# A change to a kernel

A Trainium2 kernel in raw Bass. Each change is traced through the code before it is run; then its result is given, and at the end why.

## The inputs

From the reference program:

~~~python
D_MODEL = 1024
BATCH = 1
SEQ = 256
DEPTH = 2
HEAD_DIM = 64
H_A = 4
H_B = 4
H_C = 8
D_MIX = (H_A + H_B + H_C) * HEAD_DIM
IDX_HEADS = 8
IDX_DIM = 64
TOPK_MAX = 256
DILATIONS = ((128, 1), (512, 4), (2048, 16))
Q_BLOCK = 128
D_FF = 2816
N_MOD = 9
IN_COLS = 3 * D_MIX + IDX_HEADS * IDX_DIM + IDX_DIM + IDX_HEADS
EPS = 1e-6
kernel_name = 'hybrid_dsa_stickbreak_dilated_macaron_adaln'
_drawn_inputs = setup_inputs
def setup_inputs(seed: int = 0) -> dict:
    key = jax.random.key(seed)
    ks = jax.random.split(key, 24)
    f32 = jnp.float32
    L, D = DEPTH, D_MODEL
    def nrm(k, shape, scale):
        return jax.random.normal(k, shape, f32) * scale
    def gain(k, shape):
        return 1.0 + 0.05 * jax.random.normal(k, shape, f32)
    return {
        'x': nrm(ks[0], (BATCH, SEQ, D), 1.0),
        'c': nrm(ks[1], (BATCH, D), 1.0),
        'w_ada': nrm(ks[2], (L, D, N_MOD * D), 0.5 * D ** -0.5),
        'b_ada': nrm(ks[3], (L, N_MOD * D), 0.02),
        'norm_ffn1': gain(ks[4], (L, D)),
        'w_gate1': nrm(ks[5], (L, D, D_FF), D ** -0.5),
        'w_up1': nrm(ks[6], (L, D, D_FF), D ** -0.5),
        'w_down1': nrm(ks[7], (L, D_FF, D), D_FF ** -0.5),
        'norm_mix': gain(ks[8], (L, D)),
        'w_in': nrm(ks[9], (L, D, IN_COLS), D ** -0.5),
        'qn_a': gain(ks[10], (L, HEAD_DIM)),
        'kn_a': gain(ks[11], (L, HEAD_DIM)),
        'qn_c': gain(ks[12], (L, HEAD_DIM)),
        'kn_c': gain(ks[13], (L, HEAD_DIM)),
        'g_out': gain(ks[14], (L, D_MIX)),
        'w_out': nrm(ks[15], (L, D_MIX, D), D_MIX ** -0.5),
        'norm_ffn2': gain(ks[16], (L, D)),
        'w_gate2': nrm(ks[17], (L, D, D_FF), D ** -0.5),
        'w_up2': nrm(ks[18], (L, D, D_FF), D ** -0.5),
        'w_down2': nrm(ks[19], (L, D_FF, D), D_FF ** -0.5),
    }
def setup_inputs(seed=0):
    import zlib
    import numpy as np
    out = dict(_drawn_inputs(seed))
    spreads = {}
    factors = {'norm_ffn1': 3.479,
     'qn_a': 6.543,
     'kn_a': 7.548,
     'qn_c': 5.5,
     'kn_c': 6.939,
     'norm_ffn2': 4.286}
    for name, (base, spread) in spreads.items():
        noise = np.random.default_rng([zlib.crc32(name.encode()), seed]).standard_normal(out[name].shape)
        drawn = base * np.exp(spread * noise) if base else spread * noise
        out[name] = jnp.asarray(drawn.astype(out[name].dtype))
    for name, factor in factors.items():
        out[name] = (out[name] * factor).astype(out[name].dtype)
    return out
~~~

## The kernel

This version passes the check below. Parts that the changes do not touch are left out, as marked.

~~~python
from contextlib import ExitStack
import numpy as np
import concourse.bass as bass
from concourse import mybir
F32 = mybir.dt.float32
F32R = mybir.dt.float32r
BF16 = mybir.dt.bfloat16
I32 = mybir.dt.int32
ALU = mybir.AluOpType
ACT = mybir.ActivationFunctionType
AX_X = mybir.AxisListType.X
P = 128
# ... lines 13 to 19 left out
NSLOT = 3
# ... lines 21 to 26 left out
def build(nc, x, c, w_ada, b_ada, norm_ffn1, w_gate1, w_up1, w_down1, norm_mix, w_in, qn_a, kn_a, qn_c, kn_c,
          g_out, w_out, norm_ffn2, w_gate2, w_up2, w_down2, out):
    _, S, D = x.shape
# ... lines 30 to 32 left out
    TT = S // P
# ... lines 34 to 46 left out
    U_FFN = (0, NF + NC // NSLOT + len(OUT_CHUNKS) // NSLOT)
    U_IN = NF
    U_OUT = NF + NC // NSLOT
# ... lines 50 to 66 left out
    with ctx:
# ... lines 68 to 71 left out
        raws = sb("raw", [P, NSLOT, 8 * CW])
        raw = [raws[:, k, :] for k in range(NSLOT)]
        whi = [sb(f"whi{k}", [P, 8 * CW], F32R) for k in range(NSLOT)]
        wlo = [sb(f"wlo{k}", [P, 8 * CW], F32R) for k in range(NSLOT)]
# ... lines 76 to 157 left out
        raw_full = [sem(f"raw_full{k}") for k in range(NSLOT)]
        hi_full = [sem(f"hi_full{k}") for k in range(NSLOT)]
        split_done = [sem(f"split_done{k}") for k in range(NSLOT)]
# ... lines 161 to 226 left out
        pT_ready = sem("pT_ready")
        pv_done = sem("pv_done")
        o_read = sem("o_read")
# ... lines 230 to 236 left out
        SOFT = ["C00", "C01", "C10", "C11", "A0", "A1"]
        TRS = [(s, b) for s in SOFT for b in range(int(s[-1]) + 1)]
        PVS = ["C00", "C01", "C10", "B0", "C11", "B1", "A0", "A1"]
# ... lines 240 to 246 left out
        TR_BANK = [PS[7] if tr in (("C11", 1), ("A1", 0)) else TRB for tr in TRS]
        PV_BANK = [PS[2] if job in ("B0", "B1", "A1") else PVB for job in PVS]
# ... lines 249 to 264 left out
        def nth(l, per_layer, n):
            return l * per_layer + n
# ... lines 267 to 277 left out
        Y_PARTS = [("C", 0), ("C", 1), ("AB", 0), ("AB", 1)]
        Y_COLS = {"C": (4, 8), "AB": (0, 4)}
        @block.sync
        def _(sp):
# ... lines 282 to 315 left out
            for l in range(L):
                ffn(l, U_FFN[0], v_gate, v_up, v_down, 0, 1)
                k_in = l * KT
                for n, (kind, part) in enumerate(CHUNKS):
                    w = HD + H_I if kind == "ki" else CW
                    col = at[kind] + part * CW
                    if n == QA - 1:
                        for m in (QA - 1, QA):
                            sp.wait_ge(split_done[m % NSLOT], turn(l, U_IN + m // NSLOT) + 1)
                    fill(n % NSLOT, turn(l, U_IN + n // NSLOT), chunk_cols(raw[n % NSLOT], w),
# ... lines 326 to 329 left out
                for n, (k0, nk) in enumerate(OUT_CHUNKS):
                    fill(n % NSLOT, turn(l, U_OUT + n // NSLOT),
                         raw[n % NSLOT][:, 0:nk * D].rearrange("p (k n) -> p k n", k=nk), v_out[:, bass.ds(l * KT + k0, nk), :])
# ... lines 333 to 370 left out
        def _(act):
# ... lines 372 to 428 left out
            def mix_split(l, n):
                slot = n % NSLOT
# ... lines 431 to 435 left out
                split_hi(slot, turn(l, U_IN + n // NSLOT), pieces)
# ... lines 437 to 482 left out
            def copy_pT(l, job, *blocks):
                for b in blocks:
                    n = TRS.index((job, b))
                    act.wait_ge(tr_done, nth(l, len(TRS), n + 1))
                    act.activation(pT[:, n % 3, :, :], TR_BANK[n][:, :].rearrange("p (h t) -> p h t", h=GRP), ACT.Copy).then_inc(pT_ready, 1)
# ... lines 488 to 495 left out
            def y_squares(l, t, group, read):
                a, b = ((0, 256), (256, 512), (512, 1024))[group]
                act.wait_ge(o_read, nth(l, len(PVS), PVS.index(read) + 1))
# ... lines 499 to 505 left out
            def y_high(l, part, t):
                a, b = Y_COLS[part]
                tok = slice(t * P, (t + 1) * P)
                act.wait_ge(y_f, nth(l, 4, Y_PARTS.index((part, t)) + 1))
                act.activation(hhi[:, a:b, tok], hTf[:, a:b, tok], ACT.Copy).then_inc(y_hi, 1)
            def out_first(l, k):
                split_hi(k, turn(l, U_OUT), [(whi[k][:, 0:D], raw[k][:, 0:D])])
            def stick_exps(l):
                for j in range(3):
                    act.wait_ge(zc_ready, nth(l, 3, j + 1))
                    part = z1 if j == 2 else z0[:, 2 * j:2 * j + 2, :]
                    act.activation(part, part, ACT.Exp).then_inc(a_ready, 1)
            def copy_row(m):
                act.wait_ge(row_done, DOTTED.index(m) + 1)
                if m in (6, 3):
                    act.sem_inc(ada_used[m % 2], 1)
                act.activation(pre_row(m), PRE_ROWS[DOTTED.index(m) % 2][0:1, 0:CW], ACT.Copy).then_inc(row_read, 1)
            def first_high(p):
                act.wait_ge(first_h, p + 1)
                act.activation(hhi[:, 2 * p:2 * p + 2, :], hTf[:, 2 * p:2 * p + 2, :], ACT.Copy).then_inc(first_hi, 1)
            act.wait_ge(tables, 1)
            act.preload_act_table_set("natural_log_exp_and_others")
            act.wait_ge(x_in, 16)
            for t in range(TT):
                act.activation(xn[:, t, :], xs[:, t, :], ACT.Square, accum_out=ss[:, t, 0:1])
                root(t)
            act.preload_act_table(ACT.Silu)
            copy_row(0)
            for t in range(TT):
                for half in range(2):
                    act.wait_ge(tp_done, 2 * t + half + 1)
                    act.activation(hTf[:, 4 * half:4 * half + 4, t * P:(t + 1) * P], TPB[t][half][:, :].rearrange("p (k s) -> p k s", k=4),
                                   ACT.Copy).then_inc(raw_h, 1)
            copy_row(4)
            copy_row(5)
            first_high(0)
            first_high(1)
            copy_row(6)
            copy_row(3)
            first_high(2)
            split_hi(0, 0)
            copy_row(7)
            first_high(3)
            act.sem_inc(hhi_ready, 2)
            act.sem_inc(hTf_ready, 4)
            split_hi(1, 0)
            for l in range(L):
                if l > 0:
                    boundary(l, 0, nth(l, NB * TT, 0))
                ffn(l, 0, U_IN)
                boundary(l, 1, nth(l, NB * TT, TT))
                for n in range(NC + 1):
                    if n >= 2 and n - 2 in NORMED:
                        inv_rms(l, n - 2)
                    if n == NC:
                        out_first(l, 0)
                        out_first(l, 1)
                    if n >= 1:
                        evacuate(l, n - 1)
                    if n + 2 < NC:
                        mix_split(l, n + 2)
                    if n in (4, 5, 6):
                        rel_relu(l, n - 4)
                    if n == 8:
                        exps(l, "C00")
                    if n == 9:
                        exps(l, "C01")
                    if n == 10:
                        copy_pT(l, "C00", 0)
                        softplus_log(l, 0)
                    if n == 11:
                        copy_pT(l, "C01", 0)
                        softplus_log(l, 1)
                    if n == 12:
                        copy_pT(l, "C01", 1)
                    if n == 13:
                        exps(l, "C10")
                    if n == 14:
                        copy_pT(l, "C10", 0)
                        exps(l, "C11")
                exps(l, "A0")
                stick_exps(l)
                copy_pT(l, "C11", 0, 1)
                y_squares(l, 0, 2, "C10")
                exps(l, "A1")
                copy_pT(l, "A0", 0)
                y_squares(l, 1, 2, "C11")
                y_root(2, 3)
                copy_pT(l, "A1", 0, 1)
# ... lines 595 to 607 stand in the diff
                    split_hi(k, turn(l, U_OUT + 1), [(whi[k][:, 0:nk * D], raw[k][:, 0:nk * D])])
                for k in range(2):
                    act.wait_ge(out_done, nth(l, len(OUT_CHUNKS) - 1, NSLOT + k + 1))
                    split_hi(k, turn(l, U_FFN[1]))
                boundary(l, 2, nth(l, NB * TT, 2 * TT))
                ffn(l, 1, U_LAYER if l + 1 < L else None)
        @block.vector
        def _(dve):
            for k in range(NSLOT):
                dve.sem_inc(split_done[k], 1)
            dve.memset(zero16[:, :], 0.0)
            dve.memset(ones[:, :], 1.0)
            dve.memset(heads1[:, :], 0.0)
            dve.memset(eps[:, :], EPS)
            dve.drain()
            for k in range(2):
                dve.memset(heads1[k * HD:(k + 1) * HD, k * HD:(k + 1) * HD], 1.0)
            dve.sem_inc(x_ready, TT)
            dve.wait_ge(iotas, 3)
            dve.tensor_scalar(ident[:, :], upper_i, 0.0, None, ALU.is_equal)
            dve.tensor_scalar(upper[:, :], upper_i, 0.0, None, ALU.is_ge).then_inc(tables, 1)
            dve.tensor_scalar(strictT[:, :], strict_i, 0.0, NEG, ALU.is_le, ALU.mult)
            dve.tensor_scalar(dm4, disti, DILATIONS[1][1] - 1, None, ALU.bitwise_and)
            dve.tensor_scalar(dm16, disti, DILATIONS[2][1] - 1, None, ALU.bitwise_and)
            dve.tensor_copy(distf, disti)
            dve.drain()
            dve.tensor_scalar(ge0, distf, 0.0, None, ALU.is_ge)
            dve.tensor_scalar(causal[:, :], distf, 0.0, NEG, ALU.is_lt, ALU.mult)
            dve.tensor_scalar(tmpf, dm4, 0.0, None, ALU.is_equal)
            dve.tensor_scalar(maskC, dm16, 0.0, None, ALU.is_equal)
            dve.drain()
            dve.tensor_tensor(tmpf, tmpf, maskC, ALU.add)
            dve.drain()
            dve.scalar_tensor_tensor(tmpf, distf, float(DILATIONS[0][0]), tmpf, ALU.is_le, ALU.add)
            dve.drain()
            dve.tensor_tensor(tmpf, tmpf, ge0, ALU.mult)
            dve.drain()
            dve.tensor_scalar(maskC, tmpf, 0.0, NEG, ALU.is_equal, ALU.mult)
            for m in (2, 3):
                dve.drain()
                dve.tensor_scalar(ge0, tmpf, float(m), float(np.log(m)), ALU.is_equal, ALU.mult)
                dve.drain()
                dve.tensor_tensor(maskC, maskC, ge0, ALU.add)
            def alibi(which):
                s_a, s_c = slopes()
                if which == 0:
                    for h in range(H_A):
                        dve.scalar_tensor_tensor(aliA[:, h, :], distf, -s_a[h], causal[:, :], ALU.mult, ALU.add)
                else:
                    for h in range(H_C):
                        dve.scalar_tensor_tensor(aliC[:, h, :], distf, -s_c[h], maskC, ALU.mult, ALU.add)
            def late_tables():
                dve.wait_ge(cols_done, 1)
                dve.tensor_copy(cols[:, :, :, :], PS[0][:, 0:L * KT * 13].rearrange("p (l k m) -> p l k m", l=L, k=KT))
                dve.drain()
            def weigh_rows(sums, chunks):
                for k in range(KT):
                    if k == 0:
                        dve.tensor_scalar(sums, chunks[:, :, k, :], cT[:, 0:1], None, ALU.mult)
                    else:
                        last = dve.scalar_tensor_tensor(sums, chunks[:, :, k, :], cT[:, k:k + 1], sums, ALU.mult, ALU.add)
                    if k < KT - 1:
                        dve.drain()
                last.then_inc(acc_ready, 1)
            def weigh_chunk(m):
                dve.wait_ge(pre_full[m], 16)
                weigh_rows(pre_acc[m], pre_ada[m].unsqueeze(1))
                if m == 1:
                    dve.drain().then_inc(pre_used, 1)
            def first_pair(p):
                ks = slice(2 * p, 2 * p + 2)
                both = lambda a: a.rearrange("p (m k) -> p m k", m=2)
                dve.wait_ge(sums_done, p + 1)
                dve.tensor_tensor(both(modAB[:, :])[:, :, ks], both(PRE_SUMS[p][:, 0:4]), biasL[:, 0:2, ks], ALU.add)
                dve.drain()
                dve.scalar_tensor_tensor(modA[:, ks], modA[:, ks], 1.0, colL[:, ks, N_MOD], ALU.add, ALU.mult)
                dve.drain()
                dve.wait_ge(raw_h, 2 * TT)
                for k in (2 * p, 2 * p + 1):
                    last = dve.tensor_scalar(hTf[:, k, :], hTf[:, k, :], modA[:, k:k + 1], modB[:, k:k + 1], ALU.mult, op1=ALU.add)
# ... lines 688 to 729 left out
            def y_refine(l, part):
                a, b = (2, 3) if part == "C" else (0, 2)
                cuts = ((512, 1024, 2),) if part == "C" else ((0, 256, 0), (256, 512, 1))
                v, r, q, s = (w[:, :, a:b] for w in (var, rs, tn, ss))
                dve.wait_ge(y_rs, nth(l, 2, 1 if part == "C" else 2))
# ... lines 735 to 745 left out
            def y_gain(l, part):
                a, b = Y_COLS[part]
                for t in range(TT):
                    dve.wait_ge(y_tp, nth(l, 4, Y_PARTS.index((part, t)) + 1))
                    dve.tensor_tensor(hTf[:, a:b, t * P:(t + 1) * P], TPB[t][1 if part == "C" else 0][:, :].rearrange("p (k s) -> p k s", k=4),
                                      colL[:, a:b, 12].unsqueeze(2).to_broadcast([P, 4, P]), ALU.mult).then_inc(y_f, 1)
# ... lines 752 to 841 left out
            def mix_split(l, n):
                slot = n % NSLOT
# ... lines 844 to 847 left out
                split_lo(slot, turn(l, U_IN + n // NSLOT), pieces)
            def out_first(l, k):
                split_lo(k, turn(l, U_OUT), [(wlo[k][:, 0:D], raw[k][:, 0:D], whi[k][:, 0:D])])
# ... lines 851 to 889 left out
            def logits(l, job):
# ... lines 891 to 896 left out
                if j >= 3:
                    dve.wait_ge(tr_done, nth(l, len(TRS), TRS.index((SOFT[j - 3], int(SOFT[j - 3][-1]))) + 1))
# ... lines 899 to 910 left out
            def read_out(l, job):
                t = int(job[-1])
                off = {"A": 0, "B": H_A * HD}.get(job[0], (H_A + H_B) * HD + (int(job[1]) * GRP * HD if job[0] == "C" else 0))
# ... lines 914 to 918 left out
                dve.wait_ge(pv_done, nth(l, len(PVS), PVS.index(job) + 1))
                dst = xn[:, t, off:off + GRP * HD]
                src = PV_BANK[PVS.index(job)][:, 0:GRP * HD]
                if job[0] == "B":
                    dve.tensor_copy(dst, src).then_inc(o_read, 1)
                else:
                    dve.tensor_tensor(dst.rearrange("p (h d) -> p h d", h=GRP), src.rearrange("p (h d) -> p h d", h=GRP),
                                      rsm[:, j, :].unsqueeze(2).to_broadcast([P, GRP, HD]), ALU.mult).then_inc(o_read, 1)
# ... lines 927 to 956 left out
            first_pair(1)
            weigh_chunk(2)
            first_pair(2)
            split_lo(0, 0)
            first_pair(3)
            dve.sem_inc(hi_dve, 2)
            dve.sem_inc(h_ready, 4)
            dve.sem_inc(mods_ready, 1)
            dve.wait_ge(gains_in, 8 * 16)
            dve.tensor_copy(qkgL[:, :], qkg[:, 0, :])
            for l in range(L):
                if l > 0:
                    boundary(l, 0, turn(l, U_FFN[0]))
                else:
                    split_lo(1, turn(l, U_FFN[0]))
                ffn(l, 0, U_IN)
                boundary(l, 1, turn(l, U_IN))
                for n in range(NC + 1):
                    if n >= 2 and n - 2 in NORMED:
                        head_norm(l, n - 2)
                    if l == 0 and n in (0, 1):
                        alibi(n)
                    if n + 2 < NC:
                        mix_split(l, n + 2)
                    if n == 0:
                        open_gate(l, 1)
                    if n == 2:
                        off = 6 * KT
                        read_modc(MODC_PRE + nth(l, MODC_L, 2), modc[:, off:off + KT], PS[6][:, 0:KT]).then_inc(modc_read, 1)
                    if n in (1, 2):
                        weigh_mid(l, n - 1)
                    if n == 5:
                        off = (AHEAD + 2 * WF1) * CT
                        read_modc(MODC_PRE + nth(l, MODC_L, 4), modc[:, off:off + 2 * CT], PS[5][:, 0:2 * CT])
                    if n == 4:
                        dve.wait_ge(modc_done, MODC_PRE + nth(l, MODC_L, 3))
                        dve.tensor_copy(wi[:, :, :], PVB[:, 8:8 + TT * H_I].rearrange("p (t h) -> p t h", t=TT))
                        dve.drain()
                    if n == 4:
                        weigh(l, 0)
                        take_top(0, TOPK // 16)
                    if n == 5:
                        weigh(l, 1)
                        take_top(0, TOPK // 16)
                        select(0)
                    if n == 6:
                        weigh(l, 2)
                        take_top(1, TOPK // 64)
                    if n == 7:
                        logits(l, "C00")
                        take_top(1, TOPK // 32)
                    if n == 8:
                        logits(l, "C01")
                    if n == 9:
                        stick_logits(l, 0)
                        take_top(1, TOPK // 32)
                    if n == 10:
                        stick_logits(l, 1)
                        take_top(1, TOPK // 64)
                    if n == 11:
                        read_out(l, "C00")
                        softplus(l, 0)
                        take_top(1, TOPK // 32)
                        select(1)
                    if n == 12:
                        softplus(l, 1)
                        logits(l, "C10")
                    if n == 13:
                        read_out(l, "C01")
                        logits(l, "C11")
                    if n == 14:
                        weigh_mid(l, 2)
                        logits(l, "A0")
                        minus_cum(l)
                        out_first(l, 0)
                        out_first(l, 1)
                        read_out(l, "C10")
                logits(l, "A1")
                read_out(l, "B0")
                read_out(l, "C11")
# ... lines 1037 to 1044 stand in the diff
                for n in range(NSLOT, len(OUT_CHUNKS)):
                    if n == NSLOT + 1:
                        y_gain(l, "AB")
                        y_low(l, "AB")
                    k = n % NSLOT
                    nk = OUT_CHUNKS[n][1]
                    split_lo(k, turn(l, U_OUT + 1), [(wlo[k][:, 0:nk * D], raw[k][:, 0:nk * D], whi[k][:, 0:nk * D])])
                split_lo(0, turn(l, U_FFN[1]))
                weigh_mid(l, 3)
                residual(l, 1)
                boundary(l, 2, turn(l, U_FFN[1]))
                ffn(l, 1, U_LAYER if l + 1 < L else None)
        @block.tensor
        def _(pe):
            pe.wait_ge(tables, 1)
            pe.wait_ge(rows_in, 5 * 16)
            for l in range(L):
                for k in range(KT):
                    o = (l * KT + k) * 13
                    last = pe.transpose(PS[0][:, o:o + 13], rows[:, l, k * P:(k + 1) * P], ident[0:13, 0:13])
            last.then_inc(cols_done, 1)
            def three(ps, l_hi, l_lo, r_hi, r_lo, first, last):
                pe.matmul(ps, l_hi, r_hi, start=first, stop=False)
                pe.matmul(ps, l_hi, r_lo, start=False, stop=False)
                return pe.matmul(ps, l_lo, r_hi, start=False, stop=last)
            def sum_ada(ready, slots, bank, at_=0, sums=acc):
                pe.wait_ge(acc_ready, ready)
                for slot in slots:
                    for j in range(CT):
                        last = pe.matmul(bank[:, at_:at_ + 1], sums[:, slot, j * P:(j + 1) * P], ones[:, 0:1], start=True, stop=True)
                        at_ += 1
                return last
            def dot_chunk(m):
                pe.wait_ge(pre_full[m], 16)
                n = DOTTED.index(m)
                if n >= 2:
                    pe.wait_ge(row_read, n - 1)
                for k in range(KT):
                    last = pe.matmul(PRE_ROWS[n % 2][0:1, 0:CW], cT[:, k:k + 1], pre_ada[m][:, k, :], start=k == 0, stop=k == KT - 1)
                last.then_inc(row_done, 1)
            def turn_row(m):
                p = m % 4
                pe.wait_ge(row_read, DOTTED.index(m) + 1)
                for j in range(CT):
                    at_ = m // 4 * 2 + j
                    last = pe.matmul(PRE_SUMS[p][:, at_:at_ + 1], pre_row(m)[:, j * P:(j + 1) * P], ones[0:1, 0:1], start=True, stop=True)
                return last
            def gate_pair(p):
                pe.wait_ge(first_hi, p + 1)
                if p == 0:
                    pe.wait_ge(split_done[0], 2)
                wh, wl = chunk_cols(whi[0]), chunk_cols(wlo[0])
                for low in (False, True):
                    if low:
                        pe.wait_ge(first_lo, p + 1)
                    for ft in range(2):
                        for k in (2 * p, 2 * p + 1):
                            ps, cut = (GB, SB_)[ft][:, 0:S], slice(ft * P, (ft + 1) * P)
                            if low:
                                last = pe.matmul(ps, wh[:, k, cut], hlo[:, k, :], start=False, stop=k == KT - 1)
                            else:
                                pe.matmul(ps, wh[:, k, cut], hhi[:, k, :], start=k == 0, stop=False)
                                pe.matmul(ps, wl[:, k, cut], hhi[:, k, :], start=False, stop=False)
                return last
            def sum_held(ready, at_, count, bank):
                pe.wait_ge(acc_ready, ready)
                for j in range(count):
                    last = pe.matmul(bank[:, j:j + 1], held[:, at_ + j * P:at_ + (j + 1) * P], ones[:, 0:1], start=True, stop=True)
                last.then_inc(modc_done, 1)
            def spread_gate(l, n, *halves):
                pe.wait_ge(acc_ready, nth(l, ACC_L, ACC_PRE + (2, WF1, WF1 + MID + OWN)[n]))
                for half in halves:
                    at_ = GATE_HELD[n] + half * HALF
                    last = pe.matmul(GATES[n][half][:, :], ones[:, :], held[:, at_:at_ + HALF], start=True, stop=True)
                if halves[-1] == 1:
                    last.then_inc(gate_done, 1)
            def keep_running(bank, count):
                for _ in range(count):
                    pe.matmul(bank[:, :], zero16[:, :], zero16[:, :].unsqueeze(1).to_broadcast([P, HALF // P, P]), start=True, stop=True)
            def turn_first():
# ... lines 1125 to 1147 left out
            def turn_y(l, part):
                a, b = Y_COLS[part]
                for t in range(TT):
                    pe.wait_ge(y_xn, nth(l, 4, Y_PARTS.index((part, t)) + 1))
                    for k in range(a, b):
                        last = pe.transpose(TPB[t][1 if part == "C" else 0][:, (k - a) * P:(k - a + 1) * P], xn[:, t, k * P:(k + 1) * P], ident[:, :])
                    last.then_inc(y_tp, 1)
# ... lines 1155 to 1237 left out
            def project(l, n):
                kind, part = CHUNKS[n]
                slot = n % NSLOT
# ... lines 1241 to 1244 left out
                if n > 1:
                    pe.wait_ge(split_done[slot], turn(l, U_IN + n // NSLOT) + 2)
# ... lines 1247 to 1330 left out
            def turn_probs(l, job, *blocks):
# ... lines 1332 to 1334 left out
                for b in blocks:
                    n = TRS.index((job, b))
                    if last_in_bank(TR_BANK, n):
                        pe.wait_ge(pT_ready, nth(l, len(TRS), last_in_bank(TR_BANK, n)))
# ... lines 1339 to 1343 left out
            def values(l, job):
                t = int(job[-1])
                n = PVS.index(job)
# ... lines 1347 to 1350 left out
                else:
                    pe.wait_ge(pT_ready, nth(l, len(TRS), TRS.index((job, t)) + 1))
                    off = 0 if job[0] == "A" else (H_A + H_B) * HD + int(job[1]) * GRP * HD
                    probs = lambda b, h: pT[:, TRS.index((job, b)) % 3, h, :]
                if last_in_bank(PV_BANK, n):
                    pe.wait_ge(o_read, nth(l, len(PVS), last_in_bank(PV_BANK, n)))
# ... lines 1357 to 1361 left out
            def out_block(n, t, close=False):
                k0, nk = OUT_CHUNKS[n]
                slot = n % NSLOT
                tok = slice(t * P, (t + 1) * P)
                for k in range(nk):
                    for half in range(2):
                        w = slice(k * D + half * HALF, k * D + (half + 1) * HALF)
                        ends = close and k == nk - 1
                        last = three(DB[2 * t + half][:, :], hhi[:, k0 + k, tok], hlo[:, k0 + k, tok], whi[slot][:, w], wlo[slot][:, w], False, ends)
                        if ends:
                            last.then_inc(d_done, 1)
                return last
            pe.wait_ge(silu_c, 1)
            dot_chunk(0)
            turn_first()
            dot_chunk(4)
            turn_row(0)
            turn_row(4).then_inc(sums_done, 1)
            dot_chunk(5)
            pe.wait_ge(raw_h, 2 * TT)
            sum_ada(1, [0], PRE_SUMS[1], 0, pre_acc[1])
            turn_row(5).then_inc(sums_done, 1)
            dot_chunk(6)
            dot_chunk(3)
            sum_ada(2, [0], PRE_SUMS[2], 0, pre_acc[2])
            turn_row(6).then_inc(sums_done, 1)
            dot_chunk(7)
            turn_row(3)
            turn_row(7).then_inc(sums_done, 1)
            for p in range(4):
                last = gate_pair(p)
            last.then_inc(g_done, 1)
            pe.sem_inc(modc_done, 1)
            for l in range(L):
                if l > 0:
                    turn_h(l, 0)
                ffn(l, 0)
                sum_held(nth(l, ACC_L, ACC_PRE + 6), D, 2 * KT, PS[6])
                turn_h(l, 1)
                for n in range(NC):
                    project(l, n)
                    if n == 1:
                        pe.wait_ge(gate_read, nth(l, NB, 2))
                        pe.wait_ge(acc_ready, nth(l, ACC_L, ACC_PRE + WF1))
                    if n == 3:
                        pe.wait_ge(modc_read, l + 1)
                        pe.wait_ge(proj_act, nth(l, NC - len(NORMED), 3))
                        for t in range(TT):
                            last = pe.transpose(PVB[:, 8 + t * H_I:8 + (t + 1) * H_I], wiT[:, t * P:(t + 1) * P], ident[HD:KW, HD:KW])
                        last.then_inc(modc_done, 1)
                    if n == 4:
                        sum_ada(nth(l, ACC_L, ACC_PRE + WF1 + 2), [0, 1], PS[5], 0, mid_early).then_inc(modc_done, 1)
                    if n in (3, 4, 5):
                        relevance(l, n - 3)
                    if n - 1 in NORMED:
                        sum_squares(l, n - 1)
                    if n in (6, 7):
                        attend(l, f"C0{n - 6}")
                    if n in (8, 9):
                        stick(l, n - 8)
                    if n == 9:
                        turn_probs(l, "C00", 0)
                    if n == 10:
                        values(l, "C00")
                        turn_probs(l, "C01", 0)
                    if n == 11:
                        attend(l, "C10")
                        turn_probs(l, "C01", 1)
                    if n == 12:
                        values(l, "C01")
                        attend(l, "C11")
                    if n == 13:
                        turn_probs(l, "C10", 0)
                        attend(l, "A0")
                        cumulate(l)
                values(l, "C10")
                attend(l, "A1")
                turn_probs(l, "C11", 0, 1)
                keep_running(PS[3], 4)
                values(l, "B0")
                values(l, "C11")
                turn_probs(l, "A0", 0)
                values(l, "B1")
# ... lines 1445 to 1458 stand in the diff
                                    w = slice(half * HALF, (half + 1) * HALF)
                                    if low:
                                        last = pe.matmul(DB[2 * t + half][:, :], hlo[:, k0, tok], whi[slot][:, w], start=False, stop=False)
                                    else:
                                        pe.matmul(DB[2 * t + half][:, :], hhi[:, k0, tok], whi[slot][:, w], start=True, stop=False)
                                        pe.matmul(DB[2 * t + half][:, :], hhi[:, k0, tok], wlo[slot][:, w], start=False, stop=False)
                        last.then_inc(out_done, 1)
                        continue
                    if n == 2:
                        turn_y(l, "AB")
                    if n < 4:
                        for t in range(TT):
                            last = out_block(n, t)
                        last.then_inc(out_done, 1)
                pe.wait_ge(y_lo, nth(l, 4, 4))
                for t in range(TT):
                    last = out_block(4, t)
                    if t == 0:
                        pe.wait_ge(split_done[5 % NSLOT], turn(l, U_OUT + 5 // NSLOT) + 2)
                    else:
                        last.then_inc(out_done, 1)
                    out_block(5, t, True)
                turn_h(l, 2)
                ffn(l, 1)
                if l + 1 < L:
                    sum_held(nth(l, ACC_L, ACC_PRE + WF1 + MID + NF + 1), D, 2 * KT, PS[6])
_INS = ['x', 'c', 'w_ada', 'b_ada', 'norm_ffn1', 'w_gate1', 'w_up1', 'w_down1', 'norm_mix', 'w_in', 'qn_a', 'kn_a',
        'qn_c', 'kn_c', 'g_out', 'w_out', 'norm_ffn2', 'w_gate2', 'w_up2', 'w_down2']
def kernel(**inputs):
    import numpy as _np
    import concourse.bacc as _bacc
    from concourse import mybir as _mybir
    from concourse.bass_utils import run_bass_kernel_spmd as _run
    nc = _bacc.Bacc("TRN2", target_bir_lowering=False, num_devices=1)
    arrays, args = {}, []
    for name in _INS:
        a = _np.ascontiguousarray(inputs[name])
        arrays[f"in_{name}_dram"] = a
        args.append(nc.dram_tensor(f"in_{name}_dram", a.shape, _mybir.dt.from_np(a.dtype), kind="ExternalInput").ap())
    shape = inputs["x"].shape
    args.append(nc.dram_tensor("out_0_dram", shape, _mybir.dt.float32, kind="ExternalOutput").ap())
    build(nc, *args)
    r = _run(nc, [arrays], core_ids=[0])
    return r.results[0]["out_0_dram"]
~~~

## The check

Each version is built for the chip and then run in the instruction-level simulator with its race detector on. The run must end, and the outputs must be finite and agree with the reference within bounds. A version can fail by a data race, a semaphore race, a deadlock, NaN or inf, wrong values, a read of memory that it has not written, or a refusal by the build. The simulator fills memory that was never written with NaN and refuses most reads of bytes that still belong to an earlier tile.

## Change 1, to the kernel above

~~~diff
--- before.py
+++ after.py
@@ -595,13 +595,15 @@
                 y_squares(l, 0, 1, "B0")
                 y_squares(l, 1, 1, "B1")
                 y_squares(l, 0, 0, "A0")
-                out_first(l, 2)
+                for t in range(TT):
+                    y_high(l, "C", t)
                 y_squares(l, 1, 0, "A1")
                 y_root(0, 2)
+                out_first(l, 2)
                 for n in range(NSLOT, len(OUT_CHUNKS)):
-                    if n in (NSLOT, NSLOT + 1):
+                    if n == NSLOT + 1:
                         for t in range(TT):
-                            y_high(l, ("C", "AB")[n - NSLOT], t)
+                            y_high(l, "AB", t)
                     k = n % NSLOT
                     nk = OUT_CHUNKS[n][1]
                     act.wait_ge(out_done, nth(l, len(OUT_CHUNKS) - 1, n - NSLOT + 1))
@@ -1037,8 +1039,8 @@
                 read_out(l, "B1")
                 y_refine(l, "C")
                 read_out(l, "A0")
+                y_gain(l, "C")
                 read_out(l, "A1")
-                y_gain(l, "C")
                 y_low(l, "C")
                 y_refine(l, "AB")
                 out_first(l, 2)
@@ -1445,14 +1447,17 @@
                 values(l, "A0")
                 turn_probs(l, "A1", 0, 1)
                 keep_running(PS[3], 4)
+                pe.wait_ge(pT_ready, nth(l, len(TRS), len(TRS)))
+                turn_y(l, "C")
                 values(l, "A1")
-                turn_y(l, "C")
                 for n, (k0, nk) in enumerate(OUT_CHUNKS[:-1]):
                     slot = n % NSLOT
                     pe.wait_ge(split_done[slot], turn(l, U_OUT + n // NSLOT) + 2)
                     if n == 0:
                         for low in (False, True):
                             for t in range(TT):
+                                if t == 1 and not low:
+                                    pe.wait_ge(o_read, nth(l, len(PVS), len(PVS)))
                                 pe.wait_ge(y_lo if low else y_hi, nth(l, 4, t + 1))
                                 tok = slice(t * P, (t + 1) * P)
                                 for half in range(2):
~~~

### Trace

1. The hunks, in diff order.
   - ACT: `out_first(l, 2)` moves below `y_root(0, 2)`. `y_high(l, "C", t)` moves up, between `y_squares(l, 0, 0, "A0")` and `y_squares(l, 1, 0, "A1")`. It touches hhi and hTf columns 4:8, y_f and y_hi. The loop keeps only "AB" at n == 4.
   - DVE: `y_gain(l, "C")` moves ahead of `read_out(l, "A1")` (TPB[t][1], hTf, y_tp, y_f, o_read).
   - PE: a wait on pT_ready is added, `turn_y(l, "C")` goes ahead of `values(l, "A1")`, and an o_read wait is added in output chunk 0 before t = 1 of the high pass (DB[2], DB[3]).

2. Counts. TRS has 1+2+1+2+1+2 = 9 entries and PVS has 8. At l=0 the new waits are pT_ready ≥ 9 and o_read ≥ 8; at l=1 they are 18 and 16. ACT increments pT_ready once per block in `copy_pT`, and the last block is (A1,1), number 9. DVE increments o_read once per `read_out`, in the order C00, C01, C10, B0, C11, B1, A0, A1. Both values are reached exactly once per layer by one engine.

3. Can PE stall forever at pT_ready ≥ 9? ACT issues `copy_pT(l, "A1", 0, 1)` after `y_root(2, 3)`, which follows squares of C11. It needs tr_done from `turn_probs(l, "A1", 0, 1)`, earlier on PE. `values(l, "A1")` already waited for index 8 + 1 = 9, so the demand is only moved forward by one call.

4. Does `turn_y(l, "C")` depend on anything behind it? It waits y_xn 1 and 2. The incrementing line is left out, but `y_refine(l, "C")` stands before `read_out(l, "A0")` on DVE and needs y_rs 1, presumably from `y_root(2, 3)`. None of the printed predecessors needs `values(l, "A1")`. DVE then does A0 (pv_done 7, earlier on PE), `y_gain` (y_tp from `turn_y`), and A1 (pv_done 8, next on PE). The chain advances.

5. ACT trip: squares of B0, B1 and A0 need o_read 4, 6 and 7. `y_high` C needs y_f 1, 2 from `y_gain`, which follows A0. Squares of A1 need o_read 8, which does not need y_hi. Then come `y_root(0, 2)` and `out_first(l, 2)`. DVE's `y_low` C and `y_refine` AB precede its own `out_first(l, 2)`, and neither calls for whi[2]. For n=3 ACT waits out_done 1, given by PE chunk 0, which needs slot 0 and y_lo 2. At n=4, AB needs `turn_y` AB at PE n=2, after split_done of slot 2, already issued by then. No cycle.

6. Could `turn_y` C overwrite an unread bank? The TPB map is left out. The old order put it after `values(l, "A1")` with no wait on A1's read, and y_xn can precede A0's read, so neither PS[2] nor PVB was protected from it by the printed old waits. The transposed-probability banks TRB and PS[7] were protected by the pT_ready 9 inside `values`; the added wait supplies that same protection before the transposes.

7. Could chunk 0 overwrite A1's product in PS[2]? Previously y_hi implied `y_gain` after `read_out(l, "A1")`. Now y_hi 1 implies only the A0 read. DB[0] and DB[1] start at once, while DB[2] and DB[3] follow o_read 8. The list DB is left out; the t == 1 wait fits PS[2] lying in the second pair. A1 is the only bank reader displaced, and PVB's last job A0 is read before `y_gain`. The low pass comes later in PE order, so needs no repeat.

8. SBUF overlap. `turn_y` C reads xn columns 512:1024, while A reads write 0:256. `y_high` writes hhi 4:8, whose projection readers precede `turn_y` on PE. `y_low` C may now overlap squares of A1, whose scratch destination is left out; no printed line shows it landing in hhi, hlo or hTf.

9. y_hi order remains C0, C1, AB0, AB1, and y_f and y_tp likewise; each has one incrementing engine. The operands are the old ones, so legality and space do not move.

10. Weighing: no cycle or wrong count appears. The riskiest access is the early start=True matmul into DB, closed for the second pair by `pe.wait_ge(o_read, nth(l, len(PVS), len(PVS)))`; the residue is the unseen DB map and the squares' scratch. The forecast is a pass, with a race as the alternative.

Verdict before the run: it passes the check (chance of passing: 79 in 100).

### Result

The version passed the check. It also gave the right result on a Trainium2 chip.

## Why change 1 passed

A near version failed with a data race:

~~~text
PsumBankConflict: PSUM bank conflict (core 0): DVE READ(bank2) and the earlier PE WRITE(bank2) both use PSUM bank 2, partitions 0-31, and nothing orders them: the earlier instruction is PE instruction #2327 and engine DVE is only synchronized with PE instructions through #2321.
Prior Instruction I-4718 :  PE Matmult out=[dt.float32@bank2_set:[[512, 128], [1, 512]]] in=[dt.float32r@wlo0_set:[[2048, 128], [1, 512]], dt.float32r@hhi_set+1152:[[2048, 128], [1, 128]]] start_tensor_calc=False stop_tensor_calc=False tile_size=(128, 128) tile_position=(0, 0) 
[cut]
~~~

From that version to this one:

~~~diff
--- before.py
+++ after.py
@@ -1457,4 +1457,6 @@
                         for low in (False, True):
                             for t in range(TT):
+                                if t == 1 and not low:
+                                    pe.wait_ge(o_read, nth(l, len(PVS), len(PVS)))
                                 pe.wait_ge(y_lo if low else y_hi, nth(l, 4, t + 1))
                                 tok = slice(t * P, (t + 1) * P)
~~~

The riskiest point is the bank of A1, the last job of `PVS`. With `y_gain(l, "C")` ahead of `read_out(l, "A1")`, `y_hi` no longer implies that DVE has read A1's product from `PS[2]`. In output chunk 0 PE could then overwrite that bank with a `start=True` matmul while DVE still reads it.

The line that keeps it right is `pe.wait_ge(o_read, nth(l, len(PVS), len(PVS)))`, placed before t = 1 of the high pass. A1 is the last of the 8 entries of `PVS`, so the wait means that its read is done. The low pass follows in PE order.

The near version differs only by lacking this line and the `if` above it. Its message names PE writing bank 2 from `wlo0_set` and `hhi_set+1152`: 1152 is 4·256 + 128, so k0 is 4 and t is 1. That is the high-pass matmul with `wlo` at half 0, into `DB[2]`. The DVE reader in bank 2 is likely `read_out(l, "A1")`; the message does not name its instruction.

The deciding rule, stated by the message and by the Trainium skill's PSUM page, is that two engines' accesses to one bank and quadrant must be ordered.

The trace in hindsight. The forecast was right. Step 7 decided it: `y_hi` had lost its link to A1's read, and the t == 1 wait restores the order.

The counts hold: 9 transposes, 8 value jobs, `o_read` targets 4, 6, 7 and 8 for B0, B1, A0 and A1, and xn columns 512:1024 against 0:256.

Step 7's inference that `PS[2]` lies in the second DB pair was a guess on a left-out list; the near message settles it as bank 2 at t = 1. Steps 4, 6 and 8 rested on left-out lines for y_xn, the TPB banks and the scratch of the squares. The pass shows no conflict there in the simulator; the correct chip result alone does not prove every order.

To carry over. When a read of a PSUM bank is moved behind work whose semaphore used to imply it, find the next PE writer of that bank and check that it waits on the read itself, or on something that still implies it, before its first matmul there.
